# A change to a kernel

A Trainium2 kernel in raw Bass. Each change is traced through the code before it is run; then its result is given, and at the end why.

## The inputs

From the reference program:

~~~python
D_MODEL = 1024
BATCH = 1
SEQ = 512
DEPTH = 1
D_MIX = 2 * D_MODEL
SSD_INNER = D_MIX // 2
SSD_HEAD_DIM = 64
SSD_HEADS = SSD_INNER // SSD_HEAD_DIM
SSD_GROUPS = 2
SSD_HEADS_PER_GROUP = SSD_HEADS // SSD_GROUPS
SSD_STATE = 128
CONV_WIDTH = 4
CONV_DIM = SSD_INNER + 2 * SSD_GROUPS * SSD_STATE
CHUNK = 128
POOL_WINDOWS = (2, 4, 8, 16)
POOL_WIDTH = D_MIX - SSD_INNER
POOL_GROUP_DIM = POOL_WIDTH // len(POOL_WINDOWS)
IN_PROJ_DIM = SSD_INNER + CONV_DIM + SSD_HEADS + POOL_WIDTH
MEM_LEN = 256
XATTN_HEADS = 4
XATTN_HEAD_DIM = D_MODEL // XATTN_HEADS
D_FF = int(math.ceil((8 * D_MODEL / 3) / 256) * 256)
EPS = 1e-6
DEPTH_2 = 2
CHUNK_2 = 64
Q_BLOCK = 128
N_MIXERS = 2
HEAD_DIM = 128
N_MEM = 256
MEM_HEADS = 4
MEM_WIDTH = MEM_HEADS * HEAD_DIM
MIX_WIDTH = 2 * D_MODEL
CONV_WIDTH_2 = MIX_WIDTH - MEM_WIDTH
CONV_KERNEL = 31
ATT_HEADS = (MIX_WIDTH - MEM_WIDTH) // HEAD_DIM
ATT_WIDTH = ATT_HEADS * HEAD_DIM
IDX_HEADS = 8
IDX_DIM = 64
TOPK_MAX = 256
NEG = -1e30
def setup_inputs(seed=0):
    out = dict(first_inputs(seed))
    for name, value in second_inputs(seed + 1).items():
        if name != "x":
            out[name + "_2"] = value
    return out
def setup_inputs(seed=0):
    import zlib
    import numpy as np
    out = dict(_drawn_inputs(seed))
    spreads = {}
    factors = {'conv_b': 2.897,
     'd_skip': 5.67,
     'ssd_norm': 4.102,
     'pool_scale': 4.26,
     'xattn_norm': 8.0,
     'mem_norm': 8.0,
     'ffn_norm': 3.824,
     'mem_2': 3.003,
     'mem_ln_g_2': 8.0,
     'mem_ln_b_2': 8.0,
     'a_conv_b_2': 8.0,
     'a_ln_g_2': 5.576,
     'a_ln_b_2': 8.0,
     'a_w_mkv_2': 3.614,
     'a_post_b_2': 4.059,
     'b_w_mkv_2': 4.921,
     'b_post_b_2': 5.681}
    for name, (base, spread) in spreads.items():
        noise = np.random.default_rng([zlib.crc32(name.encode()), seed]).standard_normal(out[name].shape)
        drawn = base * np.exp(spread * noise) if base else spread * noise
        out[name] = __import__('jax').numpy.asarray(drawn.astype(out[name].dtype))
    for name, factor in factors.items():
        out[name] = (out[name] * factor).astype(out[name].dtype)
    return out
~~~

## The kernel

This version passes the check below. Parts that the changes do not touch are left out, as marked.

~~~python
from contextlib import ExitStack
import numpy as np
import concourse.bass as bass
from concourse import mybir
ALU = mybir.AluOpType
ACT = mybir.ActivationFunctionType
AX = mybir.AxisListType
F32 = mybir.dt.float32
F32R = mybir.dt.float32r
P = 128
D = 1024
DT = D // P
T = 512
TT = T // P
MEM = 256
MT = MEM // P
KT = 8
WC = 256
EPS = 1e-6
LN_EPS = 1e-5
SSD_INNER = 1024
HEADS = 16
HD = 64
GROUPS = 2
HPG = HEADS // GROUPS
# ... lines 26 to 28 left out
XS = SSD_INNER // P
CHUNKS = T // P
WINDOWS = (2, 4, 8, 16)
PAD = 15
D_FF = 2816
XH_ = 4
Z0, XBC0, DT0, V0 = 0, 1024, 2560, 2576
# ... lines 36 to 49 left out
    at, n = {}, 0
    for name, size in sizes:
        at[name] = n
# ... lines 53 to 59 left out
JOBS, N_JOBS = plan(
    [("kv1_k", 4), ("kv1_v", 4), ("xbc", 6), ("dt", 1), ("v", 4), ("z", 4), ("pool", 1), ("wo_pool", 4),
     ("wo_ssd", 4), ("q1", 4), ("kva_k", 2), ("kva_v", 2), ("wo1", 4)]
    + [x for c, n in enumerate(FF_CHUNKS) for x in ((f"gu{c}", n), (f"down{c}", 4))]
    + [("kvb_k", 2), ("kvb_v", 2), ("a_glu", GLU_1), ("a_qm", 2), ("a_glu2", CT_ - GLU_1), ("a_gate", 8), ("a_out", 8),
       ("b_k", 1), ("b_v", 1), ("b_qi", 2), ("b_qm", 2), ("b_q", 6), ("b_gate", 8), ("b_out", 8)])
def mem_early_tasks(layer, n):
    return ([(f"mv{layer}_{n // 2 - 1}", 1)] if n >= 2 and n % 2 == 0 else []) + ([(f"mp{layer}_{n // 2}", 2)] if n % 2 else [])
def mem_late_tasks(layer, n):
    return [(f"ms{layer}_{n // 2}", 2)] if n < 8 and n % 2 == 0 else []
# ... lines 70 to 75 left out
def logit_banks(u):
    return 2 if UNITS[u][0] < 2 else 4
def slot_tasks(s):
    return [(f"bV{u}", 1) for u in units_of(s - 3)] + (mem_early_tasks(1, s + 1) if s < 8 else []) + \
# ... lines 80 to 89 stand in the diff
    + [t for n in range(9) for t in mem_early_tasks(0, n) + mem_late_tasks(0, n)] + [("a_mean", 1), ("a_var", 1), ("mean_a", 1), ("var_a", 1)]
    + [(f"idx{g}", 4) for g in range(5)] + mem_late_tasks(1, 0) + [t for n in range(N_SLOTS) for t in slot_tasks(n)]
    + [("mean_b", 1), ("var_b", 1), ("out", 8)])
def taps_after():
# ... lines 94 to 102 left out
BANK, BEFORE, CONV_BEFORE = [], [], []
# ... lines 104 to 131 left out
def program(nc, A, out):
    with ExitStack() as ctx:
        def sem(name):
            return ctx.enter_context(nc.semaphore(name))
# ... lines 136 to 138 left out
        def at(name, shape, offset, dt=F32):
            return nc.alloc_sbuf_tensor_at(name, shape, dt, offset=offset)
# ... lines 141 to 145 left out
        KB = 1024
# ... lines 147 to 150 left out
        rX = region(16 * KB)
        x_hi = at("x_hi", [P, DT, T], rX, F32R)
        x_lo = at("x_lo", [P, DT, T], region(16 * KB), F32R)
        rY = region(48 * KB)
        y_hi = at("y_hi", [P, 12, T], rY, F32R)
        y_lo = at("y_lo", [P, 12, T], rY + 24 * KB, F32R)
        rM = region(16 * KB)
# ... lines 158 to 168 left out
        tri = at("tri", [P, P], region(512))
# ... lines 170 to 178 left out
        mem1 = at("mem1", [P, MT, D], rS + 16 * KB)
# ... lines 180 to 184 left out
        xdt = at("xdt", [P, HEADS, HD], rS)
        xdd = at("xdd", [P, HEADS, HD], rS + 4 * KB)
        o = rS + 16 * ROW
        zs = at("zs", [P, TT, D], o)
        wbuf = at("wbuf", [P, 2, ROW], rM + 16 * KB - 8 * ROW)
        bT = at("bT", [P, GROUPS, T], o + 16 * KB)
        cT = at("cT", [P, GROUPS, T], o + 20 * KB)
        b_nat = at("b_nat", [P, CHUNKS, GROUPS * STATE], o + 24 * KB)
        cbm = at("cbm", [P, CHUNKS, GROUPS, P], o + 28 * KB)
        assert 16 * ROW + 32 * KB <= 41 * KB
# ... lines 195 to 200 stand in the diff
              enumerate(("dt_", "adt", "acs", "eacs", "dtd", "cdec"))]
        dt_, adt, acs, eacs, dtd, cdec = sm
# ... lines 203 to 208 stand in the diff
        pT = at("pT", [P, MT, XH_, T], rS + 16 * KB)
        pr = at("pr", [P, 2, XH_, MEM], rY + 16 * KB)
        mem2 = at("mem2", [P, MT, D], rY + 40 * KB)
        sst = at("sst", [P, TT, 4, XH_], rSm)
# ... lines 213 to 218 left out
        hc = at("hc", [P, CT_, HP + T], rY)
        ya_lo = at("ya_lo", [P, 8, T], rY + 26112, F32R)
        cacc = at("cacc", [P, T], rY + 26112 + 16 * KB)
# ... lines 222 to 282 left out
        w_used = sem("w_used")
        g_free = [sem("g_free0"), sem("g_free1")]
        t_ready = sem("t_ready")
        t_free = [sem(f"t_free{i}") for i in range(4)]
# ... lines 287 to 297 left out
        conv_ready, silu_ready = sem("conv_ready"), sem("silu_ready")
        xs_ready = sem("xs_ready")
        dtx, sp_e, sp_l, adt_ready = sem("dtx"), sem("sp_e"), sem("sp_l"), sem("adt_ready")
        ac_ready, ac_exp, small_ready = sem("ac_ready"), sem("ac_exp"), sem("small_ready")
        d_hi, d_lo, d_ready, pool_group = sem("d_hi"), sem("d_lo"), sem("d_ready"), sem("pool_group")
# ... lines 303 to 309 stand in the diff
        ys_hi, ys_lo = sem("ys_hi"), sem("ys_lo")
        h_done = sem("h_done")
        q_ready, mx_ready, e_ready, p_ready, pT_ready = sem("q_ready"), sem("mx_ready"), sem("e_ready"), sem("p_ready"), sem("pT_ready")
        o_hi, o_lo = sem("o_hi"), sem("o_lo")
        mem2_n, m2_hi, m2_lo, mvar = sem("mem2_n"), sem("m2_hi"), sem("m2_lo"), sem("mvar")
# ... lines 315 to 331 left out
        def w_cols(name, c0, k0=0):
            w = A[name][0]
            return lambda c: w[k0 * P:(k0 + KT) * P, bass.ds(c0 + c, WC)].rearrange("(k p) c -> p k c", p=P)
        block = ctx.enter_context(nc.Block())
        @block.sync
        def _(sp):
            def slot_free(j):
                sp.wait_ge(w_split, j - 1)
            def load(j, par, src, kt=KT, c=(0, WC)):
                h = kt // 2
                for a, b in ((0, h), (h, kt)):
                    sp.dma_start(w_raw[:, par, a:b, c[0]:c[1]], src[:, a:b, :]).then_inc(w_loaded[par], 16)
            def stream(base, n, src, step=WC):
                def one(j, par, c, wait=True):
                    if wait:
                        slot_free(j)
                    load(j, par, src(c))
                if base < 2 or n < 4:
                    for i in range(n):
                        one(base + i, (base + i) % 2, i * step, base + i >= 2)
                    return
                with sp.Fori(0, n // 2) as t:
                    for i in range(2):
                        one(t * 2 + (base + i), (base + i) % 2, t * (2 * step) + i * step)
                for i in range(n // 2 * 2, n):
                    one(base + i, (base + i) % 2, i * step)
            for s, rows in enumerate(PARAM_SETS):
                r = 0
                for name, arr, n in rows:
# ... lines 361 to 368 left out
                    sp.dma_start(p_rows[r:r + n, s, :], v).then_inc(in_small, 16)
                    r += n
            sp.dma_start(mem1[:], A["mem"][0].rearrange("(m p) d -> p m d", p=P)).then_inc(in_mem1, 16)
            sp.dma_start(x_nat[:], A["x"][0].rearrange("(m p) d -> p m d", p=P)).then_inc(in_x, 16)
            for i, n in enumerate(("dt_bias", "a_log", "d_skip")):
                sp.dma_start(bc[:, i, :], A[n][0].partition_broadcast(P)).then_inc(in_bc, 16)
            stream(JOBS["kv1_k"], 4, w_cols("w_kv", 0))
            stream(JOBS["kv1_v"], 4, w_cols("w_kv", D))
            stream(JOBS["xbc"], 6, w_cols("w_in", XBC0))
            j = JOBS["dt"]
# ... lines 379 to 389 stand in the diff
            stream(JOBS["wo_ssd"] + 2, 2, w_cols("w_out_mix", 2 * WC))
            stream(JOBS["q1"], 4, w_cols("w_q", 0))
            stream(JOBS["kva_k"], 2, w_cols("a_w_mkv_2", 0))
            stream(JOBS["kva_v"], 2, w_cols("a_w_mkv_2", MH_ * P))
            stream(JOBS["wo1"], 4, w_cols("w_o", 0))
            sp.wait_ge(kv_ready, 1)
            sp.wait_ge(t_ready, TASKS[f"s1_{TT - 1}"] + 2)
            sp.dma_start(k_m[0][:], k_t[:]).then_inc(kv_moved, 16)
            sp.dma_start(v_m[0][:], v_t[:]).then_inc(kv_moved, 16)
            f0 = 0
            for c, n in enumerate(FF_CHUNKS):
                gu = A["w_gate_up"][0].rearrange("(k p) c -> p k c", p=P)
                base = JOBS[f"gu{c}"]
                with sp.Fori(0, n // 2) as t:
                    for i in range(2):
                        par = (base + i) % 2
                        slot_free(t * 2 + (base + i))
                        for h in range(2):
                            src = gu[:, :, bass.ds(t * (2 * P) + (h * D_FF + (f0 + i) * P), P)]
                            sp.dma_start(w_raw[:, par, :, h * P:(h + 1) * P], src).then_inc(w_loaded[par], 16)
# ... lines 410 to 420 left out
            with sp.Fori(0, GLU_1 // 2) as t:
                for i in range(2):
                    par = (base + i) % 2
                    slot_free(t * 2 + (base + i))
                    for h in range(2):
                        sp.dma_start(w_raw[:, par, :, h * P:(h + 1) * P], aw[:, :, bass.ds(t * (2 * P) + (h * CW + i * P), P)]).then_inc(w_loaded[par], 16)
            stream(JOBS["a_qm"], 2, w_cols("a_w_in_2", 2 * CW))
            for i in range(GLU_1, CT_):
                j = JOBS["a_glu2"] + i - GLU_1
                slot_free(j)
                for h in range(2):
                    c = h * CW + i * P
                    sp.dma_start(w_raw[:, j % 2, :, h * P:(h + 1) * P], aw[:, :, c:c + P]).then_inc(w_loaded[j % 2], 16)
# ... lines 434 to 436 left out
            def out_halves(base, w):
                for i in range(4):
                    j = base + i
                    slot_free(j)
                    for h, r0 in enumerate((AH, 0)):
                        src = w[r0 * P:(r0 + 4) * P, i * WC:(i + 1) * WC].rearrange("(k p) c -> p k c", p=P)
                        sp.dma_start(w_raw[:, j % 2, 4 * h:4 * h + 4, :], src).then_inc(w_loaded[j % 2], 16)
# ... lines 444 to 449 left out
            for n, (c0, src, w) in enumerate(((0, int(o[1]), P), (P, int(o[4]), ID), (P + ID, int(o[4]), ID))):
                sp.dma_start(w_raw[:, j % 2, :, c0:c0 + w], bw[:, :, src:src + w]).then_inc(w_loaded[j % 2], 16)
            j = JOBS["b_v"]
            slot_free(j)
            for n, (c0, src, w) in enumerate(((0, int(o[2]), P), (P, int(o[5]), IH))):
                sp.dma_start(w_raw[:, j % 2, :, c0:c0 + w], bw[:, :, src:src + w]).then_inc(w_loaded[j % 2], 16)
# ... lines 456 to 462 left out
            for i in range(8):
                sp.wait_ge(on_ready, i + 1)
                m, h = i // 2, i % 2
                sp.dma_start(out[0, m * P:(m + 1) * P, h * T:(h + 1) * T], onat[:, i % 2, :]).then_inc(out_done[i % 2], 16)
            for done_sem in out_done:
                sp.wait_ge(done_sem, 16 * 4)
        @block.gpsimd
        def _(pool):
            pool_n = [0]
            def link(ins):
                pool_n[0] += 1
                ins.then_inc(pool_chain, 1)
                pool.wait_ge(pool_chain, pool_n[0])
# ... lines 476 to 491 left out
            def job(j, par, loads, used):
                pool.wait_ge(w_loaded[par], loads)
                if used is not None:
                    pool.wait_ge(w_used, used)
# ... lines 496 to 547 left out
        def _(pe):
# ... lines 549 to 562 left out
            def products_as_ready(j, hi, lo, wait, kt=KT, k0=0):
# ... lines 564 to 572 left out
                last.then_inc(w_used, 1)
# ... lines 574 to 581 left out
            def jobs(base, n, work):
                def one(j, par, free):
                    slot(j, par, free)
                    work(par).then_inc(w_used, 1)
# ... lines 586 to 595 left out
            def bank(i):
                if BEFORE[i]:
                    pe.wait_ge(t_free[BANK[i]], BEFORE[i])
                return t_bank[:, BANK[i], :]
            def statistic(i, n, src, base, used):
# ... lines 601 to 606 left out
                last.then_inc(t_ready, 1)
            def sq(k):
                return nring[:, k % 2, :]
            def squares_sum(i, nth, k0, k1):
                if k0 == 0:
                    bank(i)
                for k in range(k0, k1):
# ... lines 614 to 617 left out
                    else:
                        last.then_inc(t_ready, 1)
# ... lines 620 to 625 left out
            last.then_inc(t_ready, 1)
            b = bank(1)
            n = SET_ROWS[4]
            nc.tensor.transpose(b[:, 0:n], p_rows[0:n, 4, :], ident[0:n, 0:n]).then_inc(t_ready, 1)
            pe.wait_ge(mem1_n, MT)
            for i in range(4):
# ... lines 632 to 636 left out
                last.then_inc(t_ready, 1)
            pe.wait_ge(in_x, 16)
            for k in range(DT):
# ... lines 640 to 642 left out
                last.then_inc(t_ready, 1)
# ... lines 644 to 647 left out
            def xbc_T(i):
                pe.wait_ge(silu_ready, i + 1)
                b = bank(TASKS["xbcT"] + i)
                src = acc[:, i % 2, 0:T] if i < XS else bT[:, i - XS, :]
                for c in range(CHUNKS):
                    last = nc.tensor.transpose(b[:, c * P:(c + 1) * P], src[:, c * P:(c + 1) * P], ident[:])
                last.then_inc(t_ready, 1)
# ... lines 655 to 662 left out
            jobs(JOBS["dt"], 1, lambda par: products_nat(par, x_hi, x_lo, TT, n=HEADS))
            with_v = JOBS["v"]
            jobs(with_v, 2, lambda par: products_T(par, x_hi, x_lo))
            pe.wait_ge(adt_ready, 1)
# ... lines 667 to 681 stand in the diff
                b = bank(TASKS["cb"] + i)
                for q in range(4):
                    c, g = (4 * i + q) // GROUPS, q % GROUPS
# ... lines 685 to 691 stand in the diff
            for g in range(4):
                if g == 0:
                    pe.wait_ge(g_free[(j + 1) % 2], (j + 1) // 2)
                if g >= 2:
# ... lines 696 to 700 left out
            pe.nop().then_inc(w_used, 1)
            for c in range(CHUNKS):
                pe.wait_ge(xdt_ready, c + 1)
                if c < CHUNKS - 1:
                    for g in range(GROUPS):
                        b = bank(TASKS[f"state{c}"] + g)
                        nc.tensor.matmul(b, b_nat[:, c, g * STATE:(g + 1) * STATE], xdd[:, g * HPG:(g + 1) * HPG, :],
                                         start=True, stop=True).then_inc(t_ready, 1)
                if c:
                    pe.wait_ge(prev_ready, c)
                    for g in range(GROUPS):
                        b = bank(TASKS[f"yoff{c}"] + g)
                        nc.tensor.matmul(b, cT[:, g, c * P:(c + 1) * P], prev[:, g * HPG:(g + 1) * HPG, :],
                                         start=True, stop=True).then_inc(t_ready, 1)
                pe.wait_ge(m_ready, c + 1)
                for g in range(GROUPS):
# ... lines 717 to 726 stand in the diff
                for g in range(2):
                    b = bank(TASKS[f"yT{c}"] + g)
                    for q in range(4):
                        k = 4 * g + q
                        last = nc.tensor.transpose(b[:, q * P:(q + 1) * P], yv[:, k * P:(k + 1) * P], ident[:])
                    last.then_inc(t_ready, 1)
            products_as_ready(JOBS["wo_ssd"], x_hi, x_lo, lambda k: pe.wait_ge(ys_lo, 8 * (CHUNKS - 1) + k + 1))
            pe.wait_ge(mem2_n, MT)
            for i in range(4):
                b = bank(TASKS["mem2"] + i)
# ... lines 737 to 740 left out
                last.then_inc(t_ready, 1)
# ... lines 742 to 749 left out
            def p_T(m):
                pe.wait_ge(p_ready, m + 1)
                for mm in range(MT):
# ... lines 753 to 755 left out
                    last.then_inc(t_ready, 1)
            def scores(m):
                for q in range(2):
# ... lines 759 to 764 left out
                    last.then_inc(t_ready, 1)
# ... lines 766 to 777 left out
            for i in range(8):
# ... lines 779 to 781 left out
                last.then_inc(t_ready, 1)
# ... lines 783 to 806 left out
            def mem_early(layer, n):
                vn = v_m[layer]
                if n >= 2 and n % 2 == 0:
# ... lines 810 to 816 left out
                    last.then_inc(t_ready, 1)
                if n % 2:
                    m = n // 2
                    pe.wait_ge(mm_prob, 4 * layer + m + 1)
                    for mm in range(MT):
# ... lines 822 to 824 left out
                        last.then_inc(t_ready, 1)
            def mem_late(layer, n):
                kT = k_m[layer]
                if n < 8 and n % 2 == 0:
                    m = n // 2
                    pe.wait_ge(qm_ready, 2 * layer + 2)
                    for q in range(2):
# ... lines 832 to 836 left out
                        last.then_inc(t_ready, 1)
# ... lines 838 to 851 left out
            last.then_inc(t_ready, 1)
            jobs(JOBS["a_gate"] + 7, 1, lambda par: products_T(par, x_hi, x_lo))
            statistic(TASKS["a_var"], CT_, lambda k: sqa[k % len(sqa)], (csq_ready, 0), csq_used)
            def out_first(base, parts, lo0):
# ... lines 856 to 865 left out
                last.then_inc(w_used, 1)
# ... lines 867 to 876 left out
            def indexer(g):
                for i in range(4 * g, 4 * g + 4):
# ... lines 879 to 883 left out
                    nc.tensor.matmul(b[:, 0:W_OF[qb]], qiT[r, h // 2, qb * P:(qb + 1) * P], kiT[r, 0:W_OF[qb]],
                                     start=True, stop=True).then_inc(t_ready, 1)
            def transposed(u):
                pe.wait_ge(up_ready, u + 1)
                for kt in range(UNITS[u][0] + 1):
# ... lines 889 to 891 left out
                    last.then_inc(t_ready, 1)
# ... lines 893 to 904 left out
            def values(u):
# ... lines 906 to 910 left out
                last.then_inc(t_ready, 1)
# ... lines 912 to 939 left out
            for i in range(8):
# ... lines 941 to 945 left out
                last.then_inc(t_ready, 1)
        @block.scalar
        def _(act):
            def copy(o, i, scale=1.0):
                return nc.scalar.activation(o, i, ACT.Copy, scale=scale)
            def ready(i):
                act.wait_ge(t_ready, i + 1)
                return t_bank[:, BANK[i], :]
            def free(ins, i):
                ins.then_inc(t_free[BANK[i]], 1)
            act_n = [0]
            def link(ins):
                act_n[0] += 1
                ins.then_inc(act_chain, 1)
                act.wait_ge(act_chain, act_n[0])
# ... lines 961 to 966 left out
            def root(i, e=0):
# ... lines 968 to 970 left out
                act.nop().then_inc(t_free[BANK[i]], 1)
                act.nop().then_inc(std_ready, 1)
            def evac_pair(j, dst):
                act.wait_ge(w_used, j + 1)
# ... lines 975 to 980 left out
            nc.scalar.activation(mstat[:, 2:4], mstat[:, 0:2], ACT.Sqrt, bias=eps[:, 0:1], scale=1.0 / D).then_inc(mem1_sq, 1)
# ... lines 982 to 989 left out
            act.nop().then_inc(t_free[1], 1)
# ... lines 991 to 996 left out
            for k in range(DT):
# ... lines 998 to 1001 left out
                act.nop().then_inc(t_free[BANK[i]], 1)
# ... lines 1003 to 1007 left out
            for i in range(4):
# ... lines 1009 to 1011 left out
                act.wait_ge(w_used, j + 1)
                copy(k1[:, 2 * i:2 * i + 2, :], g_bank[:, 2 * (j % 2):2 * (j % 2) + 2, 0:MEM]).then_inc(g_free[j % 2], 1)
            for i in range(4):
                j = JOBS["kv1_v"] + i
                act.wait_ge(w_used, j + 1)
# ... lines 1017 to 1022 left out
            def raw_pair(i, base):
                j = base + i
                act.wait_ge(w_used, j + 1)
# ... lines 1026 to 1038 left out
            def silus(i):
                for f in range(2):
                    t = 2 * i + f
                    act.wait_ge(conv_ready, t + 1)
                    if t < XS:
                        dst = acc[:, f, 0:T]
                    elif t < XS + GROUPS:
                        dst = bT[:, t - XS, :]
                    else:
                        dst = cT[:, t - XS - GROUPS, :]
                    nc.scalar.activation(dst, acc[:, f, 0:T], ACT.Silu).then_inc(silu_ready, 1)
            def xbc_by_token(i):
                for f in range(2):
# ... lines 1052 to 1060 left out
                    act.nop().then_inc(t_free[BANK[r]], 1)
# ... lines 1062 to 1068 left out
            nc.scalar.activation(t2[:], t2[:], ACT.Exp).then_inc(sp_e, 1)
# ... lines 1070 to 1076 left out
                    copy(y_hi[:, k, :], acc[:, f, PAD:PAD + T]).then_inc(d_hi, 1)
            d_split(0)
            raw_pair(1, JOBS["v"])
            d_split(1)
            act.wait_ge(ac_ready, 1)
# ... lines 1082 to 1094 stand in the diff
                j = JOBS["z"] + i
                act.wait_ge(w_used, j + 1)
                for b in range(2):
                    ins = nc.scalar.activation(zs[:, 2 * b:2 * b + 2, i * WC:(i + 1) * WC],
                                               g_bank[:, 2 * (j % 2) + b, :].rearrange("p (m c) -> p m c", m=2), ACT.Silu)
                link(ins)
                act.nop().then_inc(g_free[j % 2], 1)
                act.nop().then_inc(zs_ready, 1)
            j = JOBS["pool"]
            for g in range(4):
                act.wait_ge(pool_group, g + 1)
# ... lines 1106 to 1116 stand in the diff
                    b = ready(TASKS[f"yT{c}"] + g)
                    for q in range(4):
                        k = 4 * g + q
                        copy(x_hi[:, k, c * P:(c + 1) * P], b[:, q * P:(q + 1) * P], col["ssd_norm"](k)).then_inc(ys_hi, 1)
            act.wait_ge(mvar, 1)
            nc.scalar.activation(mstat[:, 52:54], mstat[:, 52:54], ACT.Sqrt, bias=eps[:, 1:2]).then_inc(mvar_root, 1)
            for i in range(4):
                b = ready(TASKS["mem2"] + i)
# ... lines 1125 to 1132 left out
            def raw_hi_and_square(nth, h0, gain, hi):
                for i in range(4):
                    for k in (2 * i, 2 * i + 1):
                        act.wait_ge(h_done, h0 + k + 1)
# ... lines 1137 to 1141 left out
            def p_T(m):
                for mm in range(MT):
# ... lines 1144 to 1147 left out
                    act.nop().then_inc(t_free[BANK[i]], 1)
            def kv_evac(j, values, i, k_, v_):
                act.wait_ge(w_used, j + 1)
# ... lines 1151 to 1157 left out
            def exps1(m):
                act.wait_ge(mx_ready, m + 1)
                if m >= 2:
                    act.wait_ge(t_ready, TASKS[f"pT1_{m - 2}"] + 2)
                for q in range(2):
                    i = TASKS[f"s1_{m}"] + q
                    b = ready(i)
                    for s in range(2):
                        h = 2 * q + s
                        last = nc.scalar.activation(pr[:, m % 2, h, :], b[:, s * MEM:(s + 1) * MEM], ACT.Exp,
                                                    bias=sst[:, m, 1, h:h + 1], scale=1.0 / 16, accum_out=sst[:, m, 2, h:h + 1])
                    link(last)
                    act.nop().then_inc(t_free[BANK[i]], 1)
# ... lines 1171 to 1232 left out
            def glu_sigmoid(j, i):
                act.wait_ge(w_used, j + 1)
# ... lines 1235 to 1239 left out
            def qm_evac(layer, i, base):
                j = base + i
                act.wait_ge(w_used, j + 1)
# ... lines 1243 to 1245 left out
            def gate_evac(j, tile):
                act.wait_ge(w_used, j + 1)
# ... lines 1248 to 1250 left out
            def mem_early(layer, n):
                if n >= 2 and n % 2 == 0:
# ... lines 1253 to 1256 left out
                    act.nop().then_inc(t_free[BANK[i]], 1)
                    act.nop().then_inc(mm_o, 1)
                if n % 2:
                    m = n // 2
                    for mm in range(MT):
# ... lines 1262 to 1264 left out
                        act.nop().then_inc(t_free[BANK[i]], 1)
                        act.nop().then_inc(mm_pT, 1)
            def mem_late(layer, n):
                if n < 8 and n % 2 == 0:
                    m = n // 2
                    act.wait_ge(mm_max, 4 * layer + m + 1)
                    if m:
                        act.wait_ge(t_ready, TASKS[f"mp{layer}_{m - 1}"] + 2)
                    for q in range(2):
                        i = TASKS[f"ms{layer}_{m}"] + q
                        b = ready(i)
                        for s in range(2):
                            h = 2 * q + s
                            last = nc.scalar.activation(prm[:, h, :], b[:, s * MEM:(s + 1) * MEM], ACT.Exp,
                                                        bias=mst[:, 4 * layer + m, 1, h:h + 1], scale=float(P) ** -0.5,
                                                        accum_out=mst[:, 4 * layer + m, 2, h:h + 1])
                        link(last)
                        act.nop().then_inc(t_free[BANK[i]], 1)
# ... lines 1283 to 1333 left out
            for k in range(CT_):
                act.wait_ge(cn_ready, k + 1)
                nc.scalar.activation(hc[:, k, HP:HP + T], hc[:, k, HP:HP + T], ACT.Silu, bias=col["a_ln_b"](k),
                                     scale=col["a_ln_g"](k)).then_inc(cs_ready, 1)
# ... lines 1338 to 1442 left out
            act.wait_ge(w_used, JOBS["b_gate"] + 8)
# ... lines 1444 to 1446 left out
            for i in range(8):
# ... lines 1448 to 1452 left out
                act.nop().then_inc(t_free[BANK[r]], 1)
                act.nop().then_inc(on_ready, 1)
        @block.vector
        def _(dve):
            v = nc.vector
            chain = [0]
            def link(ins, behind=0):
                ins.then_inc(dve_chain, 1)
                chain[0] = chain[0] + 1
                dve.wait_ge(dve_chain, chain[0] - behind)
            def done(ins, *signals):
                link(ins)
                for s in signals:
                    dve.nop().then_inc(s, 1)
            def ready(i):
                dve.wait_ge(t_ready, i + 1)
                return t_bank[:, BANK[i], :]
# ... lines 1470 to 1481 left out
            def add_to_residual(base, n=4):
                for i in range(n):
                    j = base + i
                    dve.wait_ge(w_used, j + 1)
# ... lines 1486 to 1503 left out
            def rms_lo(base, k):
                dve.wait_ge(nhi_ready, base + k + 1)
                v.tensor_tensor(x_lo[:, k, :], nring[:, k % 2, :], x_hi[:, k, :].bitcast(F32), ALU.subtract).then_inc(nlo_ready, 1)
            dve.wait_ge(mem1_sq, 1)
            link(v.reciprocal(mstat[:, 4:6], mstat[:, 2:4]))
            for m in range(MT):
                v.tensor_scalar(mem1[:, m, :], mem1[:, m, :], mstat[:, 4 + m:5 + m], None, ALU.mult).then_inc(mem1_n, 1)
# ... lines 1511 to 1520 left out
            dve.wait_ge(t_ready, TASKS["x"] + DT)
# ... lines 1522 to 1526 left out
            for t in range(XT):
                f = t % 2
                dve.wait_ge(raw_ready, t + 1)
                if t >= 2:
                    dve.wait_ge(silu_ready, t - 1)
                    if t - 2 < XS:
                        dve.wait_ge(t_ready, TASKS["xbcT"] + t - 2 + 1)
# ... lines 1534 to 1540 left out
            dve.wait_ge(w_used, j + 1)
# ... lines 1542 to 1555 left out
            def window(i):
                w = WINDOWS[i]
                for f in range(2):
# ... lines 1559 to 1565 left out
                    src, s = raw, 1
                    bufs = {1: (acc,), 2: (wbuf, acc), 3: (acc, wbuf, acc), 4: (wbuf, acc, wbuf, acc)}[i + 1]
                    for b in bufs:
                        link(v.tensor_tensor(b[:, f, PAD:PAD + T], src[:, f, PAD:PAD + T], src[:, f, PAD - s:PAD - s + T], ALU.add))
                        src, s = b, 2 * s
# ... lines 1571 to 1573 left out
                    v.scalar_tensor_tensor(a[:, 16:T], a[:, 16:T], 1.0 / w, r[:, 16:T], ALU.mult, ALU.subtract).then_inc(d_ready, 1)
                for f in range(2):
                    k = 2 * i + f
                    dve.wait_ge(d_hi, k + 1)
                    v.tensor_tensor(y_lo[:, k, :], acc[:, f, PAD:PAD + T], y_hi[:, k, :].bitcast(F32), ALU.subtract).then_inc(d_lo, 1)
                dve.wait_ge(d_lo, 2 * i + 2)
            def bcast(t, c, n):
                return t[:, c, :].unsqueeze(2).to_broadcast([P, HEADS, n])
            window(0)
            r = TASKS["acs"]
            b = ready(r)
            fl = "p c h -> p (c h)"
            link(v.tensor_copy(acs[:].rearrange(fl), b[:, 0:64]))
            v.tensor_tensor(dtd[:].rearrange(fl), b[:, 64:128], acs[:].rearrange(fl), ALU.subtract)
            done(v.tensor_copy(cdec[:].rearrange(fl), b[:, 64:128]), t_free[BANK[r]], ac_ready)
            window(1)
            dve.wait_ge(ac_exp, 1)
            link(v.tensor_tensor(dtd[:], dtd[:], dt_[:], ALU.mult))
            window(2)
            window(3)
# ... lines 1594 to 1613 stand in the diff
                    dve.wait_ge(xs_ready, XS + GROUPS)
                ins = v.tensor_tensor(xdt[:], xv, bcast(dt_, c, HD), ALU.mult)
                if c < CHUNKS - 1:
                    ins = v.tensor_tensor(xdd[:], xv, bcast(dtd, c, HD), ALU.mult)
# ... lines 1618 to 1625 stand in the diff
            for k in range(8):
                dve.wait_ge(yp_hi, k + 1)
                ins = v.scalar_tensor_tensor(y_lo[:, k, :], g_bank[:, 2 * ((j + 1 + k // 2) % 2) + k % 2, :], col["pool_scale"](k),
                                             y_hi[:, k, :].bitcast(F32), ALU.mult, ALU.subtract)
                done(ins, yp_lo, *([g_free[j % 2]] * (k == 7)))
            for c in range(CHUNKS):
                xv = xs_nat(c).rearrange("p (h d) -> p h d", h=HEADS)
                halves = [slice(g * HPG, (g + 1) * HPG) for g in range(2)]
                if c:
                    dve.wait_ge(t_ready, TASKS[f"yT{c - 1}"] + 2)
                    for g in range(2):
                        r = TASKS[f"yoff{c}"] + g
                        b = ready(r).rearrange("p (h d) -> p h d", h=HPG)
                        v.tensor_tensor(y_nat[:, halves[g], :], b, eacs[:, c, halves[g]].unsqueeze(2).to_broadcast([P, HPG, HD]),
                                        ALU.mult).then_inc(t_free[BANK[r]], 1)
                    if c < CHUNKS - 1:
                        link(v.tensor_tensor(prev[:], prev[:], bcast(cdec, c, HD), ALU.mult))
                if c < CHUNKS - 1:
                    for g in range(2):
# ... lines 1645 to 1650 left out
                        if g == 0:
                            ins.then_inc(t_free[BANK[r]], 1)
                        else:
                            done(ins, t_free[BANK[r]], prev_ready)
                link(v.tensor_tensor(xdd[:], xv, bc[:, 2, :].unsqueeze(2).to_broadcast([P, HEADS, HD]), ALU.mult))
                for g in range(2):
                    r = TASKS[f"ydiag{c}"] + g
                    b = ready(r).rearrange("p (h d) -> p h d", h=HPG)
                    other = y_nat if c else xdd
                    ins = v.tensor_tensor(y_nat[:, halves[g], :], other[:, halves[g], :], b, ALU.add)
                    if g == 0:
                        ins.then_inc(t_free[BANK[r]], 1)
                    else:
                        done(ins, t_free[BANK[r]])
                if c:
# ... lines 1666 to 1673 stand in the diff
                    chunk_inputs(c + 1)
                j = JOBS["wo_pool"] + c
                dve.wait_ge(w_used, j + 1)
                for f in range(2):
# ... lines 1678 to 1681 left out
                    else:
                        done(ins, h_done, g_free[j % 2])
                for g in range(2):
                    r = TASKS[f"yT{c}"] + g
                    b = ready(r)
# ... lines 1687 to 1704 left out
            for m in range(MT):
                v.tensor_scalar(mem2[:, m, :], mem2[:, m, :], mstat[:, 40 + 2 * m:41 + 2 * m], mstat[:, 54 + m:55 + m],
                                ALU.subtract, ALU.mult).then_inc(mem2_n, 1)
            def m2_lo_part(k):
                dve.wait_ge(m2_hi, k + 1)
                v.tensor_tensor(m_lo[:, k, :], m2ring[:, k % 2, :], m_hi[:, k, :].bitcast(F32), ALU.subtract).then_inc(m2_lo, 1)
# ... lines 1711 to 1720 left out
            def residual_and_lo(base, nth, gain, hi, lo):
                for i in range(4):
                    j = base + i
                    dve.wait_ge(w_used, j + 1)
# ... lines 1725 to 1731 left out
                    for k in (2 * i, 2 * i + 1):
                        dve.wait_ge(nhi_ready, nth * DT + k + 1)
                        v.scalar_tensor_tensor(lo[:, k, :], hT[:, k, :], gain(k), hi[:, k, :].bitcast(F32),
                                               ALU.mult, ALU.subtract).then_inc(nlo_ready, 1)
# ... lines 1736 to 1738 left out
            for i in range(4):
                j = JOBS["q1"] + i
                dve.wait_ge(w_used, j + 1)
# ... lines 1742 to 1775 left out
            for c, n in enumerate(FF_CHUNKS):
                with loop(n // 2, 4) as t:
                    for i in range(2):
                        par = (JOBS[f"gu{c}"] + i) % 2
                        tile = t * 2 + (f0 + i + 1)
                        dve.wait_ge(w_used, t * 2 + (JOBS[f"gu{c}"] + i + 1))
# ... lines 1782 to 1787 left out
                        v.tensor_tensor(y_lo[:, d, :], ga[:, i:i + 1, :], y_hi[:, d, :].bitcast(F32), ALU.subtract).then_inc(ff_lo, 1)
                f0 += n
                add_to_residual(JOBS[f"down{c}"])
            def final_lo(k):
                dve.wait_ge(nhi_ready, 3 * DT + k + 1)
                v.tensor_tensor(x_lo[:, k, :], hT[:, k, :], x_hi[:, k, :].bitcast(F32), ALU.subtract).then_inc(nlo_ready, 1)
# ... lines 1794 to 1828 left out
            for b in range(2):
                dve.wait_ge(t_free[2 + b], CONV_BEFORE[b])
# ... lines 1831 to 2048 left out
~~~

## The check

Each version is built for the chip and then run in the instruction-level simulator with its race detector on. The run must end, and the outputs must be finite and agree with the reference within bounds. A version can fail by a data race, a semaphore race, a deadlock, NaN or inf, wrong values, a read of memory that it has not written, or a refusal by the build. The simulator fills memory that was never written with NaN and refuses most reads of bytes that still belong to an earlier tile.

## Change 1, to the kernel above

~~~diff
--- before.py
+++ after.py
@@ -80,10 +80,10 @@
         [(f"bT{u}", UNITS[u][0] + 1) for u in units_of(s - 2)] + ([("idx5", 4)] if s == 0 else []) + \
         [(f"bL{u}", logit_banks(u)) for u in units_of(s)] + (mem_late_tasks(1, s + 1) if s < 8 else [])
 TASKS, N_TASKS = plan(
-    [("params", 2), ("mem1", 4), ("x", DT), ("stat1", 1), ("xbcT", XS + GROUPS), ("acs", 1), ("cb", 2), ("abc0", 4)]
+    [("params", 2), ("mem1", 4), ("x", DT), ("stat1", 1), ("xbcT", XS + GROUPS), ("acs", 1), ("acsT", 1), ("cb", 2)]
     + [t for c in range(CHUNKS) for t in
        ([(f"state{c}", 2)] * (c < CHUNKS - 1) + [(f"yoff{c}", 2)] * (c > 0) + [(f"ydiag{c}", 2)]
-        + [(f"abc{c + 1}", 4)] * (c < CHUNKS - 1) + [(f"yT{c}", 2)])]
+        + [(f"yT{c}", 2)])]
     + [("mem2", 4), ("stat2", 1)]
     + [("s1_0", 2), ("s1_1", 2)] + [t for m in range(TT) for t in [(f"pT1_{m}", 2)] + ([(f"s1_{m + 2}", 2)] if m < TT - 2 else [])]
     + [("pv1", 8), ("stat3", 1), ("stat4", 1)]
@@ -195,6 +195,9 @@
         xs01 = at("xs01", [P, 2, D], rY + 16 * KB)
         xs23 = at("xs23", [P, 2, D], rY + 40 * KB)
         m_ = at("m_", [P, HEADS, P], rM)
+        m_xs = at("m_xs", [P, HEADS, P], rY + 16 * KB)
+        m_xl = at("m_xl", [P, DT, T], rX + 16 * KB)
+        acsT = at("acsT", [P, T], rM + 9 * KB)
         y_nat = at("y_nat", [P, HEADS, HD], rM + 8 * KB)
         prev = at("prev", [P, HEADS, HD], rM + 12 * KB)
         sm = [at(n, [P, CHUNKS, HEADS], rSm + 256 * i) for i, n in
@@ -203,6 +206,15 @@
         t1, t2, t3 = [at(n, [P, CHUNKS, HEADS], rM + 8 * KB + 256 * i) for i, n in enumerate(("t1", "t2", "t3"))]
         ysum = at("ysum", [P, 4, 2], rSm + 1536)
         inv_n = at("inv_n", [P, 4, 16], rSm + 1600)
+        acs_rows = nc.dram_tensor("acs_rows", (CHUNKS, HEADS, P), F32, kind="Internal").ap()
+        def decays(c, h0=0, h1=HEADS):
+            if c == 1:
+                return m_xl[:, h0 // 2:h1 // 2, 2 * P:4 * P].rearrange("p k (i q) -> p k i q", i=2)
+            return (m_xs if c == 3 else m_)[:, h0:h1, :].rearrange("p (k i) q -> p k i q", i=2)
+        def decay_of(c, h):
+            if c == 1:
+                return m_xl[:, h // 2, (2 + h % 2) * P:(3 + h % 2) * P]
+            return (m_xs if c == 3 else m_)[:, h, :]
         def xs_nat(c):
             return (xs01 if c < 2 else xs23)[:, c % 2, :]
         qT = at("qT", [P, DT, T], rS)
@@ -303,7 +315,8 @@
         mvar_root, m2_t = sem("mvar_root"), sem("m2_t")
         yp_hi, yp_lo = sem("yp_hi"), sem("yp_lo")
         zs_ready = sem("zs_ready")
-        diff_ready, seg_ready, m_ready = sem("diff_ready"), sem("seg_ready"), sem("m_ready")
+        acs_moved, acs_out, in_abc, relu_d = sem("acs_moved"), sem("acs_out"), sem("in_abc"), sem("relu_d")
+        seg_ready, m_ready = sem("seg_ready"), sem("m_ready")
         cb_ready = sem("cb_ready")
         xdt_ready, prev_ready, prev_used = sem("xdt_ready"), sem("prev_ready"), sem("prev_used")
         y_ready, ysq_ready, yr_ready, yn_ready = sem("y_ready"), sem("ysq_ready"), sem("yr_ready"), sem("yn_ready")
@@ -379,11 +392,30 @@
             slot_free(j)
             load(j, j % 2, A["w_in"][0][:, DT0:DT0 + HEADS].rearrange("(k p) c -> p k c", p=P), c=(0, HEADS))
             stream(JOBS["v"], 4, w_cols("w_in", V0))
-            stream(JOBS["z"], 4, w_cols("w_in", Z0))
+            def broadcast_decays(c):
+                src = acs_rows[c].rearrange("(k i) q -> k i q", i=2).partition_broadcast(P)
+                dst = decays(c)
+                for h in range(2):
+                    sp.dma_start(dst[:, 4 * h:4 * h + 4], src[:, 4 * h:4 * h + 4]).then_inc(in_abc, 16)
+            sp.wait_ge(acs_moved, 1)
+            sp.dma_start(acs_rows.rearrange("c h q -> h c q"), acsT[0:HEADS, :].rearrange("h (c q) -> h c q", c=CHUNKS)).then_inc(acs_out, 16)
+            stream(JOBS["z"], 2, w_cols("w_in", Z0))
+            sp.wait_ge(acs_out, 16)
+            broadcast_decays(0)
+            stream(JOBS["z"] + 2, 2, w_cols("w_in", Z0 + 2 * WC))
             j = JOBS["pool"]
             slot_free(j)
             load(j, j % 2, A["pool_w"][0].rearrange("g (k p) c -> p (g k) c", p=P))
-            stream(JOBS["wo_pool"], 4, w_cols("w_out_mix", 0, 8))
+            stream(JOBS["wo_pool"], 1, w_cols("w_out_mix", 0, 8))
+            sp.wait_ge(w_used, JOBS["z"] + 4)
+            broadcast_decays(1)
+            stream(JOBS["wo_pool"] + 1, 1, w_cols("w_out_mix", WC, 8))
+            sp.wait_ge(t_ready, TASKS["ydiag0"] + 2)
+            broadcast_decays(2)
+            stream(JOBS["wo_pool"] + 2, 1, w_cols("w_out_mix", 2 * WC, 8))
+            sp.wait_ge(y_ready, 2)
+            broadcast_decays(3)
+            stream(JOBS["wo_pool"] + 3, 1, w_cols("w_out_mix", 3 * WC, 8))
             stream(JOBS["wo_ssd"], 2, w_cols("w_out_mix", 0))
             sp.wait_ge(y_ready, CHUNKS)
             sp.dma_start(mem2[:], A["mem_2"][0].rearrange("(m p) d -> p m d", p=P)).then_inc(in_mem2, 16)
@@ -667,15 +699,11 @@
             b = bank(TASKS["acs"])
             nc.tensor.matmul(b[:, 0:64], tri[:], adt[:].rearrange("p c h -> p (c h)"), start=True, stop=True)
             nc.tensor.matmul(b[:, 64:128], ones[:], adt[:].rearrange("p c h -> p (c h)"), start=True, stop=True).then_inc(t_ready, 1)
+            b = bank(TASKS["acsT"])
+            for c in range(CHUNKS):
+                last = nc.tensor.matmul(b[0:HEADS, c * P:(c + 1) * P], adt[:, c, :], tri[:], start=True, stop=True)
+            last.then_inc(t_ready, 1)
             jobs(with_v + 2, 2, lambda par: products_T(par, x_hi, x_lo))
-            def a_bc(c):
-                for q in range(4):
-                    b = bank(TASKS[f"abc{c}"] + q)
-                    for i in range(4):
-                        h = 4 * q + i
-                        last = nc.tensor.matmul(b[:, i * P:(i + 1) * P], adt[:, c, h:h + 1].to_broadcast([P, P]), tri[:],
-                                                start=True, stop=True)
-                    last.then_inc(t_ready, 1)
             jobs(JOBS["z"], 2, lambda par: products_nat(par, x_hi, x_lo, TT))
             pe.wait_ge(silu_ready, XT)
             for i in range(2):
@@ -685,7 +713,6 @@
                     last = nc.tensor.matmul(b[:, q * P:(q + 1) * P], bT[:, g, c * P:(c + 1) * P], cT[:, g, c * P:(c + 1) * P],
                                             start=True, stop=True)
                 last.then_inc(t_ready, 1)
-            a_bc(0)
             jobs(JOBS["z"] + 2, 2, lambda par: products_nat(par, x_hi, x_lo, TT))
             j = JOBS["pool"]
             slot(j, j % 2, j // 2)
@@ -717,10 +744,8 @@
                     b = bank(TASKS[f"ydiag{c}"] + g)
                     for i in range(HPG):
                         h = g * HPG + i
-                        last = nc.tensor.matmul(b[:, i * HD:(i + 1) * HD], m_[:, h, :], xdt[:, h, :], start=True, stop=True)
+                        last = nc.tensor.matmul(b[:, i * HD:(i + 1) * HD], decay_of(c, h), xdt[:, h, :], start=True, stop=True)
                     last.then_inc(t_ready, 1)
-                if c < CHUNKS - 1:
-                    a_bc(c + 1)
                 jobs(JOBS["wo_pool"] + c, 1, lambda par: products_T(par, y_hi, y_lo))
                 pe.wait_ge(yn_ready, c + 1)
                 yv = y_nat[:].rearrange("p h d -> p (h d)")
@@ -1082,13 +1107,23 @@
             nc.scalar.activation(eacs[:], acs[:], ACT.Exp)
             nc.scalar.activation(dtd[:], dtd[:], ACT.Exp)
             nc.scalar.activation(cdec[:], cdec[:], ACT.Exp).then_inc(ac_exp, 1)
+            r = TASKS["acsT"]
+            b = ready(r)
+            link(copy(acsT[0:HEADS, :], b[0:HEADS, :]))
+            act.nop().then_inc(t_free[BANK[r]], 1)
+            act.nop().then_inc(acs_moved, 1)
             raw_pair(2, JOBS["v"])
             d_split(2)
             raw_pair(3, JOBS["v"])
             d_split(3)
             def decay(c):
-                act.wait_ge(diff_ready, c + 1)
-                nc.scalar.activation(m_[:], m_[:], ACT.Exp).then_inc(seg_ready, 1)
+                act.wait_ge(in_abc, 32 * (c + 1))
+                for h in range(HEADS):
+                    d = decay_of(c, h)
+                    ins = nc.scalar.activation(d, d, ACT.Relu, bias=acs[:, c, h:h + 1], scale=-1.0)
+                    ins.then_inc(relu_d, 1)
+                act.wait_ge(relu_d, HEADS * (c + 1))
+                nc.scalar.activation(decays(c), decays(c), ACT.Exp, scale=-1.0).then_inc(seg_ready, 1)
             for i in range(4):
                 if i == 2:
                     decay(0)
@@ -1106,11 +1141,11 @@
                 for f in range(2):
                     copy(y_hi[:, 2 * g + f, :], g_bank[:, 2 * ((j + 1 + g) % 2) + f, :], col["pool_scale"](2 * g + f)).then_inc(yp_hi, 1)
             for c in range(CHUNKS):
+                if c < CHUNKS - 1:
+                    decay(c + 1)
                 act.wait_ge(y_ready, c + 1)
                 link(nc.scalar.activation(xdd[:], y_nat[:], ACT.Square, accum_out=ysum[:, c, 0:1]))
                 nc.scalar.activation(ysum[:, c, 1:2], ysum[:, c, 0:1], ACT.Sqrt, bias=eps[:, 0:1], scale=1.0 / SSD_INNER).then_inc(ysq_ready, 1)
-                if c < CHUNKS - 1:
-                    decay(c + 1)
                 act.wait_ge(yr_ready, c + 1)
                 copy(y_nat[:], y_nat[:], ysum[:, c, 0:1]).then_inc(yn_ready, 1)
                 for g in range(2):
@@ -1594,20 +1629,8 @@
             for i in range(2):
                 r = TASKS["cb"] + i
                 b = ready(r).rearrange("p (c q) -> p c q", c=4)
-                v.tensor_tensor(cbm[:, 2 * i:2 * i + 2].rearrange("p c g q -> p (c g) q"), b,
-                                tri[:].unsqueeze(1).to_broadcast([P, 4, P]), ALU.mult).then_inc(t_free[BANK[r]], 1)
-            def diff(c):
-                for q in range(4):
-                    r = TASKS[f"abc{c}"] + q
-                    b = ready(r)
-                    for i in range(4):
-                        h = 4 * q + i
-                        ins = v.tensor_scalar(m_[:, h, :], b[:, i * P:(i + 1) * P], acs[:, c, h:h + 1], 0.0, ALU.subtract, ALU.min)
-                    if q < 3:
-                        ins.then_inc(t_free[BANK[r]], 1)
-                    else:
-                        done(ins, t_free[BANK[r]], diff_ready)
-            diff(0)
+                done(v.tensor_tensor(cbm[:, 2 * i:2 * i + 2].rearrange("p c g q -> p (c g) q"), b,
+                                     tri[:].unsqueeze(1).to_broadcast([P, 4, P]), ALU.mult), t_free[BANK[r]])
             def chunk_inputs(c):
                 xv = xs_nat(c).rearrange("p (h d) -> p h d", h=HEADS)
                 if c == 0:
@@ -1618,8 +1641,8 @@
                 ins.then_inc(xdt_ready, 1)
                 dve.wait_ge(seg_ready, c + 1)
                 for g in range(GROUPS):
-                    ms = m_[:, g * HPG:(g + 1) * HPG, :]
-                    ins = v.tensor_tensor(ms, ms, cbm[:, c, g, :].unsqueeze(1).to_broadcast([P, HPG, P]), ALU.mult)
+                    ms = decays(c, g * HPG, (g + 1) * HPG)
+                    ins = v.tensor_tensor(ms, ms, cbm[:, c, g, :].unsqueeze(1).unsqueeze(1).to_broadcast([P, HPG // 2, 2, P]), ALU.mult)
                 ins.then_inc(m_ready, 1)
             chunk_inputs(0)
             j = JOBS["pool"]
@@ -1666,8 +1689,6 @@
                     link(v.tensor_tensor(y_nat[:], y_nat[:], xdd[:], ALU.add))
                 dve.wait_ge(zs_ready, 4)
                 v.tensor_tensor(y_nat[:], y_nat[:], zs[:, c, :].rearrange("p (h d) -> p h d", h=HEADS), ALU.mult).then_inc(y_ready, 1)
-                if c < CHUNKS - 1:
-                    diff(c + 1)
                 dve.wait_ge(ysq_ready, c + 1)
                 v.reciprocal(ysum[:, c, 0:1], ysum[:, c, 1:2]).then_inc(yr_ready, 1)
                 if c < CHUNKS - 1:
~~~

### Trace

1. Hunks in order.
 - Plan: the sixteen `abc` tasks go and one `acsT` task is added, so later bank numbers shift.
 - Buffers: `m_xs` (rY+16 KB, 8 KB), `m_xl` (rX+16 KB, 16 KB), `acsT` (rM+9 KB, 2 KB), plus DRAM `acs_rows` and the helpers `decays` and `decay_of`.
 - Semaphores: `diff_ready` goes; `acs_moved`, `acs_out`, `in_abc` and `relu_d` arrive.
 - SP: one store, four broadcasts of two DMAs each, and split streams.
 - PE: the `acsT` products are added, `a_bc` goes, and `ydiag` reads `decay_of`.
 - ACT: evacuation of `acsT`, Relu then Exp, and `decay(c + 1)` moved ahead of the `y_ready` wait.
 - DVE: `diff` removed, the `cb` products linked, and `ms` now 4-D.

2. Values. `acsT` holds sum_k adt[k,h]·tri[k,q], shape [16,128] per chunk, the same sum that `abc` held on every partition. Four matmuls with `start=True` share one bank at columns 0, 128, 256 and 384. Nothing accumulates, so cleared bits cost nothing. Relu with scale -1 and bias `acs[k,h]` gives max(acs_k - acs_q, 0). Exp with scale -1 gives exp(min(acs_q - acs_k, 0)), which is the removed formula.

3. Shapes. `acs_rows[c]` becomes [8,2,128], then [P,8,2,128] by broadcast, moved in halves of four. For c = 1, h = 0 maps to row 0, columns 256:384; h = 7 to row 3, columns 384:512; h = 15 to row 7, columns 384:512. `decays(1)` names the same bytes. DVE takes [P,4,2,128] for `ms` and the same shape for `cbm`. Legal operands, consistent indices.

4. Does `acsT` hit a neighbour? It spans 9 to 11 KB of rM. `t1..t3` end at 8.75 KB. With 16*ROW at most 9 KB, ROW is at most 576, so `wbuf` takes at most 4.5 KB and begins at 11.5 KB or later. `y_nat` covers 8 to 12 KB and is first written after `ready(ydiag0)`, which needs `m_ready`, `seg_ready`, `in_abc` and, before that, `sp.wait_ge(acs_out, 16)`. The store has read `acsT` by then.

5. Does chunk 1's block destroy live `x_lo`? Taking the two regions as adjacent (the allocator is left out), `m_xl` lies on it. The last projection reads are in z+3, and SP waits `w_used >= JOBS["z"] + 4`. MATMULs complete in order, so those reads are over. The code splitting y into `x_lo` is left out in part; chunks 0 and 1 belong to columns 0:256, and chunk 2's columns come after ydiag1. The bytes are separate.

6. Chunk 3 uses `xs01`. Its last reads are chunk 1's, and `sp.wait_ge(y_ready, 2)` follows the linked `xdd` product. `y_hi` tiles 0..7 end at rY+16 KB and `y_lo` tiles begin at rY+24 KB, so both are clear. Chunk 2 refills `m_` after `TASKS["ydiag0"] + 2`, when PE has read it.

7. Neighbours on engines. ACT orders Relu before Exp by `relu_d` at 16, 32, 48, 64. On DVE, the removed `diff(0)` had a link behind the `cbm` writes; the new `done(...)` supplies one. `acs` was linked before `ac_ready`, which ACT waits for.

8. Is there a cycle? SP loads all v jobs before `acs_moved`; ACT needs only v jobs 0 and 1 and windows 0 and 1 for it. `decay(1)` needs z+2 and z+3, whose accumulators are freed by the z evacuations 0 and 1. `y_ready` 2 needs `decay(1)` only. The visible waits run forward.

9. Next, the counts on `in_abc`. Each broadcast issues two DMAs with `.then_inc(in_abc, 16)`, so ACT waits for 32, 64, 96, 128. Can broadcast 1 be issued before `act.wait_ge(in_abc, 32)` has passed? SP's gate is `w_used >= JOBS["z"] + 4`. ACT's z loop runs i = 0, i = 1, then `decay(0)`. The i = 0 and i = 1 evacuations free both accumulator pairs, so PE can finish z+2 and z+3 while ACT still stands at `in_abc`. PE's `a_bc(0)` is gone, and the printed PE lines there have nothing that waits for `decay(0)`. The pool and wo_pool loads between them follow the weight semaphores, not `in_abc`. Landing of z+2's weights proves nothing about broadcast 0 either: the Trainium skill's DMA page says completion is not FIFO per issuing engine.

10. The consequence in numbers: broadcast 0 may stand at 16 plus part of its second 16, and increments from broadcast 1 may fill the rest. Then `in_abc >= 32` passes with part of `m_` not landed. That DMA page warns of exactly this when two DMAs in flight share one semaphore. A wait for 32 is sound only if nothing beyond 32 could have been issued, and that is not ordered here.

11. The next trips. Broadcast 2 is gated by ydiag0, which implies that `decay(0)` passed but not the wait for 64 in `decay(1)`: PE gets to ydiag0 through `seg_ready` 1 and `m_ready` 1 while ACT may still stand at that wait. Broadcast 3 is gated by `y_ready` 2, which implies `decay(1)` but not the 96 wait in `decay(2)`. The same fault occurs three times. Only the last wait, 128, equals a full total.

12. Contrast with the weight loads: they use `w_loaded[par]`, and `slot_free(j)` waits for the split of job j-2, whose wait on that semaphore has passed. So the shared count there is guarded; `in_abc` has no such guard. `acs_out` carries one DMA and is sound.

13. Weighing. Formula, layouts, buffer lifetimes and progress hold on the printed lines. The bank planner and allocator are unseen. The unordered increments of `in_abc` do not depend on them, and the first is met at `decay(0)` against broadcast 1. The resulting early read would be a data race as well, but the wait itself is the first thing at fault. Forecast: a semaphore race on `in_abc`; the remaining doubt is whether the detector takes DMAs of one queue as ordered.

Verdict before the run: it fails with a semaphore race (chance of passing: 17 in 100).

### Result

The version failed with a semaphore race.

~~~text
SemaphoreRace: SP (I-346) increments semaphore 158:in_abc from 64 to 80 and is not ordered after Activation (I-9406)'s wait for it >= 64, which can be met by SP (I-340) (incremented it to 48), SP (I-341) (incremented it to 64) and also by SP (I-341) (incremented it to 64) and this update: on hardware the wait may pass after either.
~~~

## Trying a fix

Step 11 found it: I-340 and I-341 are broadcast 1, whose increments reach 48 and 64; I-346, from 64 to 80, is broadcast 2's first DMA. I-9406 is `decay(1)`'s wait for 64. Alternating semaphores separate neighbouring broadcasts, including steps 9 and 10's first pair.

~~~diff
--- before.py
+++ after.py
@@ -316,5 +316,6 @@
         yp_hi, yp_lo = sem("yp_hi"), sem("yp_lo")
         zs_ready = sem("zs_ready")
-        acs_moved, acs_out, in_abc, relu_d = sem("acs_moved"), sem("acs_out"), sem("in_abc"), sem("relu_d")
+        acs_moved, acs_out, relu_d = sem("acs_moved"), sem("acs_out"), sem("relu_d")
+        in_abc = [sem("in_abc0"), sem("in_abc1")]
         seg_ready, m_ready = sem("seg_ready"), sem("m_ready")
         cb_ready = sem("cb_ready")
@@ -397,5 +398,5 @@
                 dst = decays(c)
                 for h in range(2):
-                    sp.dma_start(dst[:, 4 * h:4 * h + 4], src[:, 4 * h:4 * h + 4]).then_inc(in_abc, 16)
+                    sp.dma_start(dst[:, 4 * h:4 * h + 4], src[:, 4 * h:4 * h + 4]).then_inc(in_abc[c % 2], 16)
             sp.wait_ge(acs_moved, 1)
             sp.dma_start(acs_rows.rearrange("c h q -> h c q"), acsT[0:HEADS, :].rearrange("h (c q) -> h c q", c=CHUNKS)).then_inc(acs_out, 16)
@@ -1118,5 +1119,5 @@
             d_split(3)
             def decay(c):
-                act.wait_ge(in_abc, 32 * (c + 1))
+                act.wait_ge(in_abc[c % 2], 32 * (c // 2 + 1))
                 for h in range(HEADS):
                     d = decay_of(c, h)
~~~

Each semaphore's waits become 32 and 64. Broadcast 2 follows ydiag0, hence `seg_ready` 1 and the wait in `decay(0)`; broadcast 3 follows `y_ready` 2, hence the wait in `decay(1)`. Increments beyond 32 are therefore ordered after the wait for 32. One semaphore is added, and no new wait can close a cycle. The main risk is a hidden data race or overlap in the reused buffers, whose allocator and some neighbouring accesses are unprinted. Chance of passing: 83 in 100.

The patched version passed the check.

The run confirms the patch; on a chip it was not run. It cures the fault: the wait in `decay(c)` counts only broadcasts of its own parity, and the next of that parity is issued after that wait has passed. No order is added, no overlap is given up and the whole change stays. All four broadcasts are covered, and the printed code shows no other place to mend. The overlap that the forecast feared did not appear.

## Why change 1 failed

The rule comes from the message: an increment that a wait for at least a count did not count, and that could stand in for one that it counted, races with it unless it is ordered after the wait, or after the increments that the wait counted. The gate of broadcast 2 gives neither.

Before the change no DMA brought this data: `a_bc` and `diff` passed it through PSUM, and `diff(c + 1)` came behind `y_ready` for chunk c, which needs `decay(c)`, so `diff_ready` was never a step ahead of its wait.

A chip is exposed too: part of broadcast 2's increments could stand in for missing ones of broadcast 1, and Relu would read bytes that have not landed. The Trainium skill's DMA page reports stale reads of this kind on trn2; this kernel was not run on a chip.

The trace in hindsight. The forecast of a semaphore race on `in_abc` was right. Step 11 decided it: its account of broadcast 2 against the wait for 64 is the reported pair.

Step 13's "the first is met at `decay(0)` against broadcast 1" is not what the run named: the message has the wait in `decay(1)`. Step 9's "Landing of z+2's weights proves nothing about broadcast 0 either" is too strong. SP issues those loads behind broadcast 0, and `w_used >= JOBS["z"] + 4` needs them landed. By the DMA page a completion increment lands only after every earlier write from its SDMA engine, and "not FIFO" bites where the later DMA uses fewer engines. Both transfers here have 128 partitions outermost, so each uses all sixteen engines. Broadcast 1's increments then come after the ones that the wait for 32 counted, which fits the run naming a later pair; how the detector derives that order is not shown. Step 11's "The same fault occurs three times" is then one too many: the waits for 64 and 96 have it, because neither `ydiag0` nor `y_ready` 2 needs the weights loaded behind the counted broadcast.

Step 10's "only if nothing beyond 32 could have been issued" is too strict: later increments are also safe when ordered after the counted ones. At the wait for 64 they were not.

The result settles step 13's doubt: SP's queue order did not satisfy the detector. Step 5 rested on a guessed adjacency of regions and on left-out lines. The patched version keeps those placements and gates, so the simulator accepts them.

To carry over. When several DMA batches share one semaphore and the consumer waits for growing totals, check that each batch's issue gate implies that the consumer has passed the previous total, or that the counted DMAs have landed; a gate that proves only an earlier chunk's consumption is one step short.
